# A change to a kernel

A Trainium2 kernel in Tile for eight cores. Each change is traced through the code before it is run; then its result is given, and at the end why.

## The inputs

From the reference program:

~~~python
D_MODEL = 1024
BATCH = 1
SEQ = 1024
DEPTH = 2
N_META = 16
BLOCK = 128
MLA_HEADS = 4
Q_LORA = 256
KV_LORA = 256
QK_NOPE = 128
QK_ROPE = 64
QK_HEAD = QK_NOPE + QK_ROPE
V_HEAD = 128
MLA_WIDTH = MLA_HEADS * V_HEAD
RET_HEADS = 4
RET_HEAD = 128
RET_WIDTH = RET_HEADS * RET_HEAD
MIX_WIDTH = MLA_WIDTH + RET_WIDTH
IN_SIZES = (Q_LORA, KV_LORA, QK_ROPE, RET_WIDTH, RET_WIDTH, RET_WIDTH, RET_WIDTH)
N_IN = sum(IN_SIZES)
D_FF = -(-(8 * D_MODEL) // (3 * 256)) * 256
ROPE_BASE = 10000.0
EPS = 1e-6
NEG_INF = -1e30
kernel_name = "hybrid_mla_retention_swiglu"
_drawn_inputs = setup_float32
def setup_float32(seed: int = 0) -> dict:
    key = jax.random.key(0)
    ks = jax.random.split(key, 20)
    def w(k, shape, fan_in):
        return jax.random.normal(k, shape, jnp.float32) * fan_in ** -0.5
    def gain(k, shape):
        return 1.0 + 0.02 * jax.random.normal(k, shape, jnp.float32)
    return {
        "x": jax.random.normal(ks[0], (BATCH, SEQ, D_MODEL), jnp.float32),
        "meta_tokens": jax.random.normal(ks[1], (N_META, D_MODEL), jnp.float32),
        "attn_norm_g": gain(ks[2], (DEPTH, D_MODEL)),
        "w_in": w(ks[3], (DEPTH, D_MODEL, N_IN), D_MODEL),
        "q_a_norm_g": gain(ks[4], (DEPTH, Q_LORA)),
        "w_q_b": w(ks[5], (DEPTH, Q_LORA, MLA_HEADS * QK_HEAD), Q_LORA),
        "kv_a_norm_g": gain(ks[6], (DEPTH, KV_LORA)),
        "w_kv_b": w(ks[7], (DEPTH, KV_LORA, MLA_HEADS * (QK_NOPE + V_HEAD)), KV_LORA),
        "q_norm_g": gain(ks[8], (DEPTH, QK_HEAD)),
        "k_norm_g": gain(ks[9], (DEPTH, QK_HEAD)),
        "mla_out_norm_g": gain(ks[10], (DEPTH, MLA_WIDTH)),
        "ret_norm_g": gain(ks[11], (DEPTH, RET_WIDTH)),
        "ret_norm_b": 0.02 * jax.random.normal(ks[12], (DEPTH, RET_WIDTH), jnp.float32),
        "w_out": w(ks[13], (DEPTH, MIX_WIDTH, D_MODEL), MIX_WIDTH),
        "ffn_norm_g": gain(ks[14], (DEPTH, D_MODEL)),
        "w_gate_up": w(ks[15], (DEPTH, D_MODEL, 2 * D_FF), D_MODEL),
        "w_down": w(ks[16], (DEPTH, D_FF, D_MODEL), D_FF),
    }
def setup_float32(seed=0):
    import zlib
    import numpy as np
    out = dict(_drawn_inputs(seed))
    spreads = {}
    factors = {'q_a_norm_g': 4.605,
     'q_norm_g': 4.995,
     'k_norm_g': 4.458,
     'mla_out_norm_g': 3.331,
     'ret_norm_g': 6.061,
     'ret_norm_b': 5.621,
     'ffn_norm_g': 3.393}
    for name, (base, spread) in spreads.items():
        noise = np.random.default_rng([zlib.crc32(name.encode()), seed]).standard_normal(out[name].shape)
        drawn = base * np.exp(spread * noise) if base else spread * noise
        out[name] = __import__('jax').numpy.asarray(drawn.astype(out[name].dtype))
    for name, factor in factors.items():
        out[name] = (out[name] * factor).astype(out[name].dtype)
    return out
def setup_inputs():
    return {k: jnp.asarray(v).astype(jnp.bfloat16) for k, v in setup_float32(0).items()}
~~~

## The kernel

This version passes the check below. Parts that the changes do not touch are left out, as marked.

~~~python
import ml_dtypes
import numpy as np
import concourse.bass as bass
import concourse.tile as tile
from concourse import mybir
F32 = mybir.dt.float32
BF = mybir.dt.bfloat16
FH = mybir.dt.float16
ACT = mybir.ActivationFunctionType
ALU = mybir.AluOpType
AX = mybir.AxisListType
ALL = ("core_a", "core_b", "hbm")
GROUPS = [list(range(8))]
T = 130
# ... lines 15 to 18 left out
def host_tables():
# ... lines 20 to 24 left out
    rope = np.zeros((8, 128, 4, T), np.float32)
    mask = np.zeros((8, 128, 1024), np.float32)
# ... lines 27 to 32 left out
    for c in range(8):
# ... lines 34 to 36 left out
        rope[c, :, 0] = np.tile(np.cos(am).T, (4, 1))
        rope[c, :, 1] = np.tile(np.sin(am).T, (4, 1))
        rope[c, :, 2] = np.tile(np.cos(ar).T, (2, 1))
        rope[c, :, 3] = np.tile(np.sin(ar).T, (2, 1))
        q = 128 * c + np.arange(128)
        mask[c] = np.where(q[:, None] >= np.arange(1024)[None], 0.0, NEG)
# ... lines 43 to 53 left out
    t["rope"] = rope.reshape(8 * 128, 4 * T)
    t["mask"] = mask.reshape(8 * 128, 1024).astype(ml_dtypes.bfloat16)
    t["percore"] = np.concatenate([coef, mmask, mdec], 2).reshape(8 * 128, 164)
    d = idx[None, :] - idx[:, None]
    dec = np.stack([np.where(d >= 0, np.exp(np.maximum(d, 0) * lg[h]), 0.0) * ks for h in range(4)], 1)
    xi = np.broadcast_to(np.stack([np.exp((idx + 1) * lg[h]) for h in range(4)])[None], (128, 4, 128))
# ... lines 60 to 66 left out
    t["cst"] = np.concatenate([a.reshape(128, -1) for a in (dec, xi, zeta, zm, reph)], 1).astype(np.float16)
    def rot(D, n):
        m = np.zeros((128, 128))
        for b in range(n):
            for i in range(D // 2):
                m[b * D + i, b * D + i + D // 2] = -1.0
                m[b * D + i + D // 2, b * D + i] = 1.0
        return m
    r64, r128 = rot(64, 2), rot(128, 1)
# ... lines 76 to 88 left out
def kernel(tc, ins, outs):
    nc = tc.nc
    V, S, G, P, SY = nc.vector, nc.scalar, nc.gpsimd, nc.tensor, nc.sync
    tabs = {k: nc.inline_tensor(np.ascontiguousarray(v), name="tab_" + k) for k, v in host_tables().items()}
    out = outs[0]
    pid = G.partition_id()
    from contextlib import ExitStack
    with ExitStack() as st:
        cp = st.enter_context(tc.sbuf_pool(name="cst", bufs=1))
        wp = st.enter_context(tc.sbuf_pool(name="wts", bufs=1))
# ... lines 99 to 109 stand in the diff
        def bc(ap, shape):
            return ap.to_broadcast(list(shape))
        st.enter_context(tc.manual_schedule(engines={mybir.EngineType.PE, mybir.EngineType.Activation, mybir.EngineType.DVE, mybir.EngineType.SP}))
        ones = cp.tile([128, 768], BF, name="ones")
        S.dma_start(out=ones[:], in_=tabs["ones"][:, :])
        xt = act("xt", [128, 1024], BF)
        SY.dma_start(out=xt[:], in_=ins["x"][0])
# ... lines 117 to 121 left out
        def warm(n):
            pw = mm([128, 512])
            for i in range(n):
                P.matmul(pw[:], dum[:, 0:128], dum[:], start=True, stop=True)
        ga1 = cp.tile([16, 128], BF, name="ga1")
        SY.dma_start(out=ga1[:], in_=ins["attn_norm_g"].rearrange("l (k p) -> (l k) p", p=128))
        mt = act("mt", [2, 1024], BF)
        S.dma_start(out=mt[:], in_=ins["meta_tokens"][:, :])
        S.preload_act_table_set("natural_log_exp_and_others")
        rope = cp.tile([128, 4, T], F32, name="rope")
        G.dma_start(out=rope[:].rearrange("p a t -> p (a t)"), in_=tabs["rope"][bass.ds(pid * 128, 128), :])
        ga2 = cp.tile([12, 256], BF, name="ga2")
        V.memset(ga2[:], 0.0)
        gb = cp.tile([40, 128], BF, name="gb")
        off = {"k_norm_g": 8, "q_norm_g": 10}
        S.dma_start(out=ga2[0:4, 0:128], in_=ins["kv_a_norm_g"].rearrange("l (k p) -> (l k) p", p=128))
        SY.dma_start(out=ga2[8:10, 0:192], in_=ins["k_norm_g"][:, :])
        mats = cp.tile([128, 640], FH, name="mats")
        S.dma_start(out=mats[:], in_=tabs["mats"][:, :])
        pc = cp.tile([128, 164], F32, name="pc")
        G.dma_start(out=pc[:], in_=tabs["percore"][bass.ds(pid * 128, 128), :])
        mask = cp.tile([128, 1024], BF, name="mask")
        G.dma_start(out=mask[:], in_=tabs["mask"][bass.ds(pid * 128, 128), :])
        S.dma_start(out=ga2[4:8, 0:128], in_=ins["q_a_norm_g"].rearrange("l (k p) -> (l k) p", p=128))
        S.dma_start(out=ga2[10:12, 0:192], in_=ins["q_norm_g"][:, :])
        cst = cp.tile([128, 1544], FH, name="cst")
        r = 0
        for n, k in (("mla_out_norm_g", 8), ("ret_norm_g", 8), ("ret_norm_b", 8), ("ffn_norm_g", 16)):
            G.dma_start(out=gb[r:r + k, :], in_=ins[n].rearrange("l (k p) -> (l k) p", p=128))
# ... lines 151 to 154 left out
        o1024, o256, o1 = [ones[:, 128 * i:128 * i + 128] for i in range(3)]
        opar = [ones[:, 384 + 128 * i:512 + 128 * i] for i in range(2)]
        identb = ones[:, 640:768]
        dec = cst[:, 0:512]
        xi = cst[:, 512:1024]
# ... lines 160 to 175 left out
        def gains(nm, g_, n, w_=1):
            gf = cp.tile([128, w_, n], F32, name=nm + "f")
            pg = mm([128, w_, n], BF)
            for i in range(w_):
                P.transpose(pg[:, i], g_[:, 128 * i:128 * i + 128], identb[0:n, 0:n])
            V.tensor_copy(out=gf[:], in_=pg[:])
            return gf[:].rearrange("p w n -> p (w n)")
        def diags(a, b):
            for i in range(a, b):
                V.tensor_scalar(diag[:, i, :], ident, pc[:, i:i + 1], None, op0=ALU.mult)
# ... lines 186 to 193 left out
        V.tensor_copy(out=h[:, 0:4, 0:128], in_=pst[0][:])
        S.copy(h[:, 4:8, 0:128], pst[1][:])
        V.tensor_copy(out=h[:, :, 128:130], in_=psm[:])
        GN = gains("ga1", ga1, 16)
        def ring(name, shape, tag="ring", bufs=7):
            return wp.tile(list(shape), BF, name=name, tag=tag, bufs=bufs)
        queue = []
        def wdma(out, in_):
            d = SY.dma_start(out=out, in_=in_)
            queue.append(d)
# ... lines 204 to 206 left out
        def wload(l):
            w = {}
            win = ins["w_in"][l].rearrange("(k p) n -> p k n", p=128)
            wa = wp.tile([128, 8, 576], BF, name="wa", tag="wa", bufs=1)
            wdma(wa[:, :, 256:576], win[:, :, 256:576])
            wkv = wp.tile([128, 2, 1024], BF, name="wkv", tag="wkv", bufs=1)
            wdma(wkv[:], ins["w_kv_b"][l].rearrange("(k p) n -> p k n", p=128))
            wdma(wa[:, :, 0:256], win[:, :, 0:256])
            wq = wp.tile([128, 2, 768], BF, name="wq", tag="wq", bufs=1)
            w["a"], w["kv"], w["q"] = wa, wkv, wq
            for i, nm in ((1, "rk"), (2, "rv"), (0, "rq"), (3, "rg")):
# ... lines 218 to 248 left out
        def powm(o, i, eps):
            S.activation(o, i, ACT.Ln, bias=epsc[:, 0:1] if eps == EPS else epsc[:, 1:2])
            S.activation(o, o, ACT.Exp, scale=-0.5)
        GRP = ((0, 3), (3, 3), (6, 2))
        class Norm:
            def __init__(self, gain, TT):
                self.gain, self.TT = gain, TT
                self.hg = act("hg", [128, 8, T], F32)
# ... lines 257 to 268 stand in the diff
            def finish(self):
                TT = self.TT
                warm(4)
                hn = act("hn", [128, 8, T], FH)
                rs = act("rs", [128, T], F32)
                powm(rs[:, 0:TT], self.ps[:, 0:TT], EPS)
                for a in range(0, 6, 2):
                    V.tensor_tensor(hn[:, a:a + 2, 0:TT], self.hg[:, a:a + 2, 0:TT],
                                    bc(rs[:, 0:TT].unsqueeze(1), [128, 2, TT]), op=ALU.mult)
                for k in (6, 7):
                    V.scalar_tensor_tensor(hn[:, k, 0:TT], h[:, k, 0:TT], self.gain[:, k:k + 1], rs[:, 0:TT], op0=ALU.mult, op1=ALU.mult)
                return hn
        def lin(ps, w, c0, n, src, t0, t1):
            for k in range(8):
                P.matmul(ps, w[:, k, c0:c0 + n], src[:, k, t0:t1], start=k == 0, stop=k == 7)
        na = Norm(GN[:, 0:8], T)
# ... lines 285 to 291 stand in the diff
        for l in range(2):
            first = l == 0
            TQ = T if first else 128
            hn = na.finish()
# ... lines 296 to 304 stand in the diff
                    for i in range(2):
                        lin(two(pb, j, TT)[:, i], w_[nm_], 256 * j + 128 * i, 128, hn, 0, TT)
            sqk = act("sqk", [128, 3, T], BF)
            sqq = act("sqq", [128, 2, T], BF)
            ckn = act("ckn", [128, 2, T], FH)
# ... lines 310 to 315 left out
            msend = act("msend", [2, 2, 512], FH)
            mvsend = act("mvsend", [2, 512], FH)
            rk_ = act("rk_", [128, 4, T], F32)
            sqn = act("sqn", [128, 4, T], BF)
            rqn = act("rqn", [128, 4, T], F32)
            sqn2 = act("sqn2", [128, 4, T], BF)
# ... lines 322 to 326 left out
            kh = act("kh", [128, 4, T], FH)
            qh = act("qh", [128, 4, T], FH)
# ... lines 329 to 331 left out
            for i in range(2):
                lin(pkv[:, i, :], w["a"], 256 + 128 * i, 128, hn, 0, T)
            lin(pkv[0:64, 2, :], w["a"], 512, 64, hn, 0, T)
            S.activation(sqk[:, 0:2, :], pkv[:, 0:2, :], ACT.Square)
            if first:
                V.tensor_copy(out=ga2[:, 192:256], in_=ga2[:, 128:192])
                GA = gains("ga2", ga2, 12, 2)
            V.tensor_scalar(kpe[:], pkv[0:64, 2, :], GA[0:64, 12 + ko + l:13 + ko + l], None, op0=ALU.mult)
            pcq = mm([128, 2, T])
            for i in range(2):
                lin(pcq[:, i, 0:TQ], w["a"], 128 * i, 128, hn, 0, TQ)
# ... lines 343 to 346 left out
            S.activation(sqk[0:64, 2, :], pkv[0:64, 2, :], ACT.Square)
            S.activation(sqq[:, :, 0:TQ], pcq[:, :, 0:TQ], ACT.Square)
            for k in range(2):
                V.scalar_tensor_tensor(ckn[:, k, :], pkv[:, k, :], GA[:, 2 * l + k:2 * l + k + 1], rkv[:], op0=ALU.mult, op1=ALU.mult)
            prd = mm([128, 2, T])
            P.matmul(prd[:, 0, :], dupT[0:64, :], kpe[:], start=True, stop=True)
            P.matmul(prd[:, 1, :], rdupT[0:64, :], kpe[:], start=True, stop=True)
# ... lines 354 to 360 stand in the diff
                linear(w, "rk", T, (0,), prk)
            pss2 = mm([128, T])
            for k in range(2):
                P.matmul(pss2[:, 0:TQ], o256, sqq[:, k, 0:TQ], start=k == 0, stop=k == 1)
            powm(rq_[:, 0:TQ], pss2[:, 0:TQ], EPS)
# ... lines 366 to 371 stand in the diff
                    hh = 2 * j + i
                    for k in range(2):
                        P.matmul(two(pk, j, T)[:, i], w["kv"][:, k, hh * 256:hh * 256 + 128], ckn[:, k, :], start=k == 0, stop=k == 1)
                S.activation(sqn[:, 2 * j:2 * j + 2, :], two(pk, j, T), ACT.Square)
            wv = w["kv"][:, :, :].rearrange("p k (h c) -> p k h c", h=4)
# ... lines 377 to 379 left out
            for j in range(2):
                psk = mm([128, 2, T])
                for i in range(2):
                    P.matmul(psk[:, i, :], o1, sqn[:, 2 * j + i, :], start=True, stop=False)
                    P.matmul(psk[:, i, :], o1[0:64, :], sqk[0:64, 2, :], start=False, stop=True)
                powm(rk_[:, 2 * j:2 * j + 2, :], psk[:], 192 * EPS)
                V.scalar_tensor_tensor(ksend[:, j, 0:2, :], two(pk, j, T), GA[:, ko + l:ko + l + 1],
                                       rk_[:, 2 * j:2 * j + 2, :], op0=ALU.mult, op1=ALU.mult)
                for p_ in range(2):
                    sl = slice(64 * p_, 64 * p_ + 64)
                    V.tensor_tensor(ksend[sl, j, 2, :], krr[sl, :], rk_[sl, 2 * j + p_, :], op=ALU.mult)
            S.copy(vsend[:], pv[:])
# ... lines 392 to 394 left out
            S.copy(mvsend[:], pvm[:])
            with tc.collective(replica_groups=GROUPS, shared_outs=[KT[:], VA[:], mallv[:]], sems=4, stream="kv") as cc:
                inc = []
                for j in range(2):
                    inc.append(cc.remote_dma_broadcast_einops(KT[:, j].rearrange("p r a t -> p r (a t)"),
# ... lines 400 to 402 left out
                inc.append(cc.remote_dma_broadcast_einops(VA[:], vsend[:], remote_sem=cc.sems[2], repeat="R p f -> S p R f"))
# ... lines 404 to 411 left out
            S.activation(sqr[:, :, 0:TQ], pqr[:, :, 0:TQ], ACT.Square)
            pq = big([128, 2, 512])
            for j in range(2):
                for i in range(2):
                    hh = 2 * j + i
# ... lines 417 to 423 stand in the diff
                pr = mm([128, 2, T])
                for i in range(2):
                    P.matmul(pr[:, i, 0:TT], r128T, src[:, 2 * j + i, 0:TT], start=True, stop=True)
                return pr
            def rope_out(o, ps, pr, j, TT, eng):
                t1 = act("t1", [128, 2, T], F32, bufs=2)
                t2 = act("t2", [128, 2, T], F32, bufs=2)
# ... lines 431 to 437 stand in the diff
            for j in range(2):
                psq = mm([128, 2, T])
                for i in range(2):
                    P.matmul(psq[:, i, 0:TQ], o1, sqn2[:, 2 * j + i, 0:TQ], start=True, stop=False)
                    P.matmul(psq[:, i, 0:TQ], opar[i], sqr[:, j, 0:TQ], start=False, stop=True)
                powm(rqn[:, 2 * j:2 * j + 2, 0:TQ], psq[:, :, 0:TQ], 192 * EPS)
            linear(w, "rv", T, (0,), prv)
            S.copy(rv16[:, 0:2, :], two(prv, 0, T))
            for j in range(2):
                V.scalar_tensor_tensor(qn[:, 2 * j:2 * j + 2, 0:TQ], two(pq, j, TQ), GA[:, qo + l:qo + l + 1],
                                       rqn[:, 2 * j:2 * j + 2, 0:TQ], op0=ALU.mult, op1=ALU.mult)
            for p_ in range(2):
                sl = slice(64 * p_, 64 * p_ + 64)
                V.scalar_tensor_tensor(qr16[sl, :, 0:TQ], pqr[sl, :, 0:TQ], GA[sl, 12 + qo + l:13 + qo + l], rqn[sl, p_::2, 0:TQ],
# ... lines 452 to 457 stand in the diff
            for i in range(4):
                P.transpose(pkt[:, i, :], kh[:, i, 0:128], ident)
            if first:
                V.tensor_copy(out=zeta[:], in_=cst[:, 1024:1032])
            V.tensor_tensor(kz[:], pkt[:], bc(zeta[:, 0:4].unsqueeze(2), [128, 4, 128]), op=ALU.mult)
            pv2 = mm([128, 4, 128], FH)
            for i in range(4):
                P.transpose(pv2[:, i, :], rv16[:, i, 0:128], ident)
            S.copy(rv[:], pv2[:])
            pm = mm([2, 8, 128], FH)
# ... lines 468 to 481 stand in the diff
                i2 = cc.remote_dma_broadcast_einops(UA[:], usend[:], remote_sem=cc.sems[1], repeat="R p f -> S p R f")
# ... lines 483 to 488 stand in the diff
            t1 = act("t1", [128, 2, T], F32, bufs=2)
            t2 = act("t2", [128, 2, T], F32, bufs=2)
            V.tensor_tensor(t1[:, :, 0:TQ], qr16[:, :, 0:TQ], bc(rope[:, 0:1, 0:TQ], [128, 2, TQ]), op=ALU.mult)
            V.tensor_tensor(t2[:, :, 0:TQ], prt[:, :, 0:TQ], bc(rope[:, 1:2, 0:TQ], [128, 2, TQ]), op=ALU.mult)
# ... lines 493 to 533 stand in the diff
            smm = act("smm", [128, 4, 16], F32)
            nb = act("nb", [128, 4], F32)
            ssum = act("ssum", [128, 8], F32)
            oss = act("oss", [128, 8], F32)
            y = act("y", [128, 8, T], FH)
            hd = {}
            def metascores():
# ... lines 541 to 544 left out
                V.tensor_reduce(mx[:], psm_[:], axis=AX.X, op=ALU.max)
                S.copy(smm[:], psm_[:])
            def scores(hh):
                pS = big([128, 1024])
                for a in range(2):
# ... lines 550 to 559 stand in the diff
                S.activation(pmz2[:, hh % 2, 0:16], smm[:, hh, :], ACT.Exp, bias=nb[:, hh:hh + 1], scale=sc, accum_out=ssum[:, 4 + hh:5 + hh])
                s_ = ssum[:, hh:hh + 1]
                hd["P", hh] = pr_
            def turn(hh):
                pT = mm([128, 8, 128], FH)
                for i in range(8):
                    P.transpose(pT[:, i, :], hd["P", hh][:, 128 * i:128 * i + 128], ident)
                P.transpose(hd["X"][:, hh, :], pmz2[:, hh % 2, :], ident)
                pt = act("pt", [128, 8, 128], FH, bufs=2)
                V.tensor_copy(out=pt[:], in_=pT[:])
                ptm = act("ptm", [128, 128], FH, bufs=2)
                V.tensor_copy(out=ptm[:], in_=hd["X"][:, hh, :])
                hd["T", hh] = (pt, ptm)
            def values(hh):
                pt, ptm = hd["T", hh]
                po = hd["O"][:, hh, :]
                P.matmul(po, ptm[:], mallv[:, 128 * hh:128 * hh + 128], start=True, stop=False)
                for i in range(8):
                    P.matmul(po, pt[:, i, :], VA[:, i, 128 * hh:128 * hh + 128], start=False, stop=i == 7)
            def rms_rows(po_, l2, ss, nm):
                junk = act("osq", [128, 128], BF)
                S.activation(junk[:], po_, ACT.Square, scale=128.0 ** -0.5, accum_out=ss)
                S.activation(ss, ss, ACT.Ln, bias=l2)
                S.activation(ss, ss, ACT.Exp, scale=-0.5)
                o = act(nm, [128, 128], FH, bufs=2)
                V.tensor_scalar(o[:], po_, ss, None, op0=ALU.mult)
                return o
            def onorm(hh):
                s_ = ssum[:, hh:hh + 1]
                V.tensor_tensor(s_, s_, ssum[:, 4 + hh:5 + hh], op=ALU.add)
                V.tensor_scalar(oss[:, 4 + hh:5 + hh], s_, s_, EPS, op0=ALU.mult, op1=ALU.mult)
                hd["N", hh] = rms_rows(hd["O"][:, hh, :], oss[:, 4 + hh:5 + hh], oss[:, hh:hh + 1], "on")
            def yout(hh):
                P.transpose(hd["X"][:, 4 + hh, :], hd["N", hh][:], ident)
                S.activation(y[:, hh, 0:128], hd["X"][:, 4 + hh, :], ACT.Copy, scale=GB[:, mo + hh:mo + hh + 1])
            def stack(src, nm):
                ps = mm([128, 128])
                for hh in range(4):
                    P.matmul(ps[:], reph[:, 128 * hh:128 * hh + 128], src[:, 128 * hh:128 * hh + 128], start=hh == 0, stop=hh == 3)
                b = act(nm, [128, 128], FH)
                V.tensor_copy(out=b[:], in_=ps[:])
                return b
            def gnorm(po_, nh, nm):
# ... lines 603 to 609 left out
                V.scalar_tensor_tensor(mv[:, 0:nh, 0], mv[:, 0:nh, 0], -1.0, mv[:, 0:nh, 1], op0=ALU.mult, op1=ALU.mult)
                o = act(nm, [128, 4, 128], FH)
                for i in range(nh):
                    S.activation(o[:, i, :], po_[:, i, :], ACT.Identity, scale=mv[:, i, 1:2], bias=mv[:, i, 0:1])
                return o
            def metastate():
                kmz = act("kmz", [128, 4, 128], FH)
                for i in range(4):
                    V.tensor_scalar(kmz[:, i, :], mall[:, 0, 128 * i:128 * i + 128], zeta[:, 4 + i:5 + i], None, op0=ALU.mult)
                pu0 = mm([128, 4, 128])
                for i in range(4):
                    P.matmul(pu0[:, i, :], kmz[:, i, :], mall[:, 1, 128 * i:128 * i + 128], start=True, stop=True)
                u0 = act("u0", [128, 4, 128], FH)
                S.copy(u0[:], pu0[:])
                return u0
            def state(u0):
                pst_ = mm([128, 4, 128])
                for i in range(4):
                    P.matmul(pst_[:, i, :], diag[:, i, :], u0[:, i, :], start=True, stop=False)
                    for c in range(8):
                        P.matmul(pst_[:, i, :], diag[:, 4 * c + 4 + i, :], UA[:, c, 128 * i:128 * i + 128], start=False, stop=c == 7)
                sst = act("sst", [128, 4, 128], FH)
                S.copy(sst[:], pst_[:])
                return sst
# ... lines 634 to 639 left out
            def yret(orn):
# ... lines 641 to 644 left out
                V.tensor_tensor(tt[:], prT[:], sg[:, :, 0:128], op=ALU.mult)
                V.tensor_tensor(y[:, 4:8, 0:128], tt[:], sgb[:, :, 0:128], op=ALU.add)
            def mq_scores():
                for i, src in enumerate((qn, qrz, qh)):
                    G.tensor_copy(out=qmz[:, i, :, 0:2], in_=src[:, :, 128:130])
                qm = [qmz[:, i].rearrange("p h i -> p (h i)") for i in range(3)]
                pm_ = mm([128, 4, 16])
                for hh in range(4):
                    P.matmul(pm_[:, hh, :], qm[0], KT[:, hh // 2, :, hh % 2, 128:130], start=True, stop=False)
                    P.matmul(pm_[:, hh, :], qm[1], KT[:, hh // 2, :, 2, 128:130], start=False, stop=True)
                smq = act("smq", [128, 64], F32)
                mq = act("mq", [128, 2], F32)
                V.tensor_tensor(smq[:], pm_[:].rearrange("p h k -> p (h k)"), mmask, op=ALU.add)
                V.tensor_reduce(mq[:, 0:1], smq[:], axis=AX.X, op=ALU.max)
                V.tensor_scalar(mq[:, 1:2], mq[:, 0:1], -sc, None, op0=ALU.mult)
                sume = act("sume", [128, 3], F32)
                S.activation(sz[:, 0, 0:64], smq[:], ACT.Exp, bias=mq[:, 1:2], scale=sc, accum_out=sume[:, 0:1])
                V.tensor_scalar(sume[:, 1:2], sume[:, 0:1], sume[:, 0:1], EPS, op0=ALU.mult, op1=ALU.mult)
                hd["vst"] = stack(mallv, "vst")
                return qm, sume
            def mq_ret(qm):
                pkm = mm([128, 4, 128], FH)
                for i in range(4):
                    P.transpose(pkm[:, i, :], mall[:, 0, 128 * i:128 * i + 128], ident)
                kmT = act("kmT", [128, 4, 16], FH)
                V.tensor_copy(out=kmT[:], in_=pkm[:, :, 0:16])
                hd["rst"] = stack(mall[:, 1], "rst")
                prm = mm([128, 64])
                P.matmul(prm[:], qm[2], kmT[:].rearrange("p h k -> p (h k)"), start=True, stop=True)
                V.tensor_tensor(sz[:, 1, 0:64], prm[:], mdec, op=ALU.mult)
            def mq_out():
                pzt = mm([128, 2, 128], FH)
                for i in range(2):
                    P.transpose(pzt[:, i, :], sz[:, i, :], ident)
                szt = act("szt", [128, 2, 128], FH)
                V.tensor_copy(out=szt[:], in_=pzt[:])
                pom = mm([128, 2, 128])
                P.matmul(pom[:, 0, :], szt[:, 0, :], hd["vst"][:], start=True, stop=True)
                P.matmul(pom[:, 1, :], szt[:, 1, :], hd["rst"][:], start=True, stop=True)
                return pom
            def mq_norm(pom, sume):
                onm = rms_rows(pom[:, 0, :], sume[:, 1:2], sume[:, 2:3], "onm")
                orm = gnorm(pom[:, 1:2, :], 1, "orm")
                return onm, orm
            def mq_y(onm, orm):
                pmT = mm([128, 2, 128], FH)
                P.transpose(pmT[:, 0, :], onm[:], ident)
                P.transpose(pmT[:, 1, :], orm[:, 0, :], ident)
                v0 = pmT[:, 0, :].rearrange("p (h i) -> p h i", h=4)
                v1 = pmT[:, 1, :].rearrange("p (h i) -> p h i", h=4)
                V.tensor_tensor(y[:, 0:4, 128:130], v0[:, :, 0:2], bc(GB[:, mo:mo + 4].unsqueeze(2), [128, 4, 2]), op=ALU.mult)
                tm = act("tm", [128, 4, 2], F32)
                V.tensor_tensor(tm[:], v1[:, :, 0:2], sg[:, :, 128:130], op=ALU.mult)
# ... lines 698 to 746 stand in the diff
                    for k in ks:
# ... lines 748 to 766 stand in the diff
                pg = mm([128, 2, T])
                pu_ = mm([128, 2, T])
                for j in range(2):
                    lin(pg[:, j, 0:TQ], w["g%d" % i], 128 * j, 128, hf, 0, TQ)
                for j in range(2):
                    lin(pu_[:, j, 0:TQ], w["g%d" % i], 256 + 128 * j, 128, hf, 0, TQ)
                th = act("th", [128, 2, T], F32, bufs=2)
                last_tanh = S.activation(th[:, :, 0:TQ], pg[:, :, 0:TQ], ACT.Tanh, scale=0.5)
                tg = act("tg", [128, 2, T], F32, bufs=2)
                V.scalar_tensor_tensor(tg[:, :, 0:TQ], th[:, :, 0:TQ], 1.0, pg[:, :, 0:TQ], op0=ALU.add, op1=ALU.mult)
                V.tensor_tensor(aa[:, 2 * i:2 * i + 2, 0:TQ], pu_[:, :, 0:TQ], tg[:, :, 0:TQ], op=ALU.mult)
            if first:
                pre = S.preload_act_table_set("natural_log_exp_and_others")
                tc.add_manual_dep(pre.ins, last_tanh.ins.name, mybir.DependencyInfo(mybir.DependencyClass.NoSync, mybir.DependencyReason.DATA),
                                  reason="table order")
                w2 = wload(1)
                na = Norm(GN[:, 8:16], T)
                pg3 = acc3()
                def down(g, ks):
                    o0, n = GRP[g]
                    for k in ks:
# ... lines 788 to 796 stand in the diff
                    down(g, range(16, 22))
                    V.scalar_tensor_tensor(h[:, o0:o0 + n, :], pg3[g][:, 0:n, :], 0.5, h[:, o0:o0 + n, :], op0=ALU.mult, op1=ALU.add)
# ... lines 799 to 804 stand in the diff
        hT = act("hT", [128, 1024], F32)
        for a in range(2):
            pf = mm([128, 4, 128])
# ... lines 808 to 815 stand in the diff
            for k in ks:
                P.matmul(pd[q], aa[:, k, 0:128], w["d%d" % (k // 4)][:, k % 4, 256 * q:256 * q + 256], start=k == 0, stop=k == 21)
        for k in range(16):
            for q in range(4):
                down2(q, range(k, k + 1))
        for q in range(4):
            down2(q, range(16, 22))
            V.scalar_tensor_tensor(om[:, q, :], pd[q], 0.5, hT[:, 256 * q:256 * q + 256], op0=ALU.mult, op1=ALU.add)
        evs = [ev[q // 2][:, q % 2] for q in range(4)]
        with tc.collective(replica_groups=GROUPS, shared_outs=evs, sems=4, stream="o") as cc:
            inc = [cc.remote_dma_broadcast_einops(evs[q], om[:, q, :], remote_sem=cc.sems[q], repeat="R p f -> S p R f") for q in range(4)]
# ... lines 827 to 830 left out
~~~

## The check

Each version is built for the chip and then run in the instruction-level simulator with its race detector on. The run must end, and the outputs must be finite and agree with the reference within bounds. A version can fail by a data race, a semaphore race, a deadlock, NaN or inf, wrong values, a read of memory that it has not written, or a refusal by the build. The simulator fills memory that was never written with NaN and refuses most reads of bytes that still belong to an earlier tile. Tile gives a tile its slot at its first write; tiles of one tag take their slots in the order in which the code first writes them, while other ready work may be reordered; a deadlock over slots is found when the kernel is built. The race detector takes semaphore waits and drains, with what follows from them, as order. Queue order serves between TensorE's matmuls and transposes, except in the row-tile case below; on another engine it does not order a compute instruction's write after an earlier compute instruction's read, whatever the distance. It also counts as data races, when nothing orders them, two engines on one PSUM bank and 32-partition quadrant, reads included; two matmuls from different row tiles of one tiling mode into one bank and quadrant; and two Pool instructions in which different Q7 cores both read or both write the same 16 partitions, the cores being counted from each operand's start partition. A wait on an engine's compute instruction covers its earlier compute instructions. Most reads of SBUF or PSUM bytes last written under another tensor's name are refused, padding included.

## Change 1, to the kernel above

~~~diff
--- before.py
+++ after.py
@@ -99,11 +99,12 @@
         ap_ = st.enter_context(tc.sbuf_pool(name="act", bufs=1))
         pp = st.enter_context(tc.psum_pool(name="ps", bufs=1))
         def mm(shape=(128, 512), dt=F32, n=None):
-            return pp.tile(list(shape), dt, name="mm", tag="mm", bufs=4)
+            return pp.tile(list(shape), dt, name="mm", tag="mm", bufs=6)
         def big(shape, dt=F32):
-            return pp.tile(list(shape), dt, name="big", tag="big", bufs=2)
+            return pp.tile(list(shape), dt, name="big", tag="big", bufs=1)
         SH = {"kh16": ("x16", 2), "rv16": ("x16", 2), "qh16": ("x16", 2), "rk_": ("rn", 1), "rqn": ("rn", 1), "sqn": ("sqn", 1),
-              "sqn2": ("sqn", 1), "xt": ("b2k", 2), "mt": ("b2k", 2), "sq": ("b2k", 2), "om": ("b2k", 2), "hT": ("hg", 1), "identf": ("on", 2)}
+              "sqn2": ("sqn", 1), "xt": ("b2k", 2), "mt": ("b2k", 2), "sq": ("b2k", 2), "om": ("b2k", 2), "hT": ("hg", 1), "identf": ("on", 2),
+              "sS0": ("aa", 1), "sS1": ("hg", 1)}
         def act(name, shape, dt, bufs=1):
             tag, bufs = SH.get(name, (name, bufs))
             return ap_.tile(list(shape), dt, name=name, tag=tag, bufs=bufs)
@@ -257,12 +258,12 @@
                 self.sq = act("sq", [128, 8, T], BF)
                 self.ps = None
             def feed(self, a, n):
-                TT = self.TT
-                S.activation(self.sq[:, a:a + n, 0:TT], h[:, a:a + n, 0:TT], ACT.Square)
+                S.activation(self.sq[:, a:a + n, 0:self.TT], h[:, a:a + n, 0:self.TT], ACT.Square)
+            def sums(self, a, n):
                 if self.ps is None:
                     self.ps = mm([128, T])
                 for k in range(a, a + n):
-                    P.matmul(self.ps[:, 0:TT], o1024, self.sq[:, k, 0:TT], start=k == 0, stop=k == 7)
+                    P.matmul(self.ps[:, 0:self.TT], o1024, self.sq[:, k, 0:self.TT], start=k == 0, stop=k == 7)
             def scale(self, a, n, eng):
                 eng.tensor_tensor(self.hg[:, a:a + n, 0:self.TT], h[:, a:a + n, 0:self.TT],
                                 bc(self.gain[:, a:a + n].unsqueeze(2), [128, n, self.TT]), op=ALU.mult)
@@ -285,7 +286,8 @@
         w = wload(0)
         na.feed(0, 4)
         na.feed(4, 4)
-        warm(3)
+        na.sums(0, 4)
+        na.sums(4, 4)
         na.scale(0, 3, V)
         na.scale(3, 3, V)
         S.dma_start(out=cst[:], in_=tabs["cst"][:, :])
@@ -296,9 +298,18 @@
             KT = wp.tile([128, 2, 8, 3, T], FH, name="KT", tag="kt", bufs=1)
             VA = wp.tile([128, 8, 512], FH, name="VA", tag="vu", bufs=2)
             UA = wp.tile([128, 8, 512], FH, name="UA", tag="vu", bufs=2)
+            if first:
+                dg = iter(range(0, 36, 3))
+            def diag_step():
+                if first:
+                    i = next(dg, None)
+                    if i is not None:
+                        diags(i, i + 3)
             ko, qo = off["k_norm_g"], off["q_norm_g"]
             go, bo = off["ret_norm_g"] + 4 * l, off["ret_norm_b"] + 4 * l
             def two(t, j, TT):
+                if isinstance(t, list):
+                    return t[j][:, :, 0:TT]
                 return t[:, j, 0:2 * T].rearrange("p (a t) -> p a t", a=2)[:, :, 0:TT]
             def linear(w_, nm_, TT, js, pb):
                 for j in js:
@@ -354,7 +365,8 @@
             for i in range(2):
                 V.tensor_tensor(kr[:, i, :], prd[:, i, :], rope[:, i, :], op=ALU.mult)
             V.tensor_tensor(krr[:], kr[:, 0, :], kr[:, 1, :], op=ALU.add)
-            prk = big([128, 2, 512])
+            diag_step()
+            prk = [mm([128, 2, T])]
             if first:
                 warm(2)
             else:
@@ -366,6 +378,7 @@
             for k in range(2):
                 V.scalar_tensor_tensor(cqn[:, k, 0:TQ], pcq[:, k, 0:TQ], GA[:, 4 + 2 * l + k:5 + 2 * l + k], rq_[:, 0:TQ],
                                        op0=ALU.mult, op1=ALU.mult)
+            diag_step()
             pk = big([128, 2, 512])
             for j in range(2):
                 for i in range(2):
@@ -417,7 +430,10 @@
                     for k in range(2):
                         P.matmul(two(pq, j, TQ)[:, i], w["q"][:, k, hh * 128:hh * 128 + 128], cqn[:, k, 0:TQ], start=k == 0, stop=k == 1)
                 S.activation(sqn2[:, 2 * j:2 * j + 2, 0:TQ], two(pq, j, TQ), ACT.Square)
+            prk.append(mm([128, 2, T]))
             linear(w, "rk", T, (0, 1) if first else (1,), prk)
+            diag_step()
+            diag_step()
             for j in range(2):
                 S.copy(kh16[:, 2 * j:2 * j + 2, :], two(prk, j, T))
             def rot(src, j, TT):
@@ -431,7 +447,7 @@
                 V.tensor_tensor(t1[:, :, 0:TT], ps, bc(rope[:, 2:3, 0:TT], [128, 2, TT]), op=ALU.mult)
                 V.tensor_tensor(t2[:, :, 0:TT], pr[:, :, 0:TT], bc(rope[:, 3:4, 0:TT], [128, 2, TT]), op=ALU.mult)
                 eng.tensor_tensor(o[:, 2 * j:2 * j + 2, 0:TT], t1[:, :, 0:TT], t2[:, :, 0:TT], op=ALU.add)
-            prv = big([128, 2, 512])
+            prv = [mm([128, 2, T]), mm([128, 2, T])]
             for j in range(2):
                 pr = rot(kh16, j, T)
                 rope_out(kh, two(prk, j, T), pr, j, T, V)
@@ -452,6 +468,8 @@
                                        op0=ALU.mult, op1=ALU.mult)
             linear(w, "rv", T, (1,), prv)
             S.copy(rv16[:, 2:4, :], two(prv, 1, T))
+            diag_step()
+            diag_step()
             kz = act("kz", [128, 4, 128], FH)
             rv = act("rv", [128, 4, 128], FH)
             pkt = mm([128, 4, 128], FH)
@@ -468,14 +486,12 @@
             for i in range(4):
                 P.transpose(pm[:, i, :], kh[:, i, 128:130], ident)
                 P.transpose(pm[:, 4 + i, :], rv16[:, i, 128:130], ident)
-            S.copy(msend[:].rearrange("p a f -> p (a f)"), pm[:].rearrange("p a f -> p (a f)"))
-            prq = big([128, 2, 512])
-            linear(w, "rq", TQ, (0,), prq)
             pu = mm([128, 4, 128])
             for i in range(4):
                 P.matmul(pu[:, i, :], kz[:, i, :], rv[:, i, :], start=True, stop=True)
             usend = act("usend", [128, 512], FH)
             S.copy(usend[:], pu[:].rearrange("p a f -> p (a f)"))
+            S.copy(msend[:].rearrange("p a f -> p (a f)"), pm[:].rearrange("p a f -> p (a f)"))
             with tc.collective(replica_groups=GROUPS, shared_outs=[mall[:], UA[:]], sems=2, stream="u") as cc:
                 i1 = cc.remote_dma_broadcast_einops(mall[0:16].rearrange("p a f -> p (a f)"), msend[:].rearrange("p a f -> p (a f)"),
                                                     remote_sem=cc.sems[0], repeat="R p f -> S (R p) f")
@@ -483,6 +499,7 @@
                 cc.wait_inc(cc.sems[0], i1, acquire=[mall[:]])
                 cc.wait_inc(cc.sems[1], i2, acquire=[UA[:]])
             fload(l, w)
+            diag_step()
             prt = mm([128, 2, T])
             for j in range(2):
                 P.matmul(prt[:, j, 0:TQ], r64T, qr16[:, j, 0:TQ], start=True, stop=True)
@@ -493,41 +510,47 @@
             for p_ in range(2):
                 sl = slice(64 * p_, 64 * p_ + 64)
                 V.tensor_tensor(qrz[sl, p_::2, 0:TQ], t1[sl, :, 0:TQ], t2[sl, :, 0:TQ], op=ALU.add)
-            linear(w, "rq", TQ, (1,), prq)
+            diag_step()
+            if first:
+                GB = gains("gb", gb, 40)
             qh16 = act("qh16", [128, 4, T], FH)
-            for j in range(2):
-                S.copy(qh16[:, 2 * j:2 * j + 2, 0:TQ], two(prq, j, TQ))
-            prg = big([128, 2, 512])
-            linear(w, "rg", TQ, (0,), prg)
-            for j in range(2):
-                pr = rot(qh16, j, TQ)
-                rope_out(qh, two(prq, j, TQ), pr, j, TQ, V)
             qx = act("qx", [128, 4, 128], FH)
-            G.tensor_tensor(qx[:], qh[:, :, 0:128], xi.rearrange("p (h t) -> p h t", h=4), op=ALU.mult)
-            linear(w, "rg", TQ, (1,), prg)
             sg = act("sg", [128, 4, T], F32)
             sgb = act("sgb", [128, 4, T], F32)
-            for j in range(2):
-                V.tensor_scalar(sg[:, 2 * j:2 * j + 2, 0:TQ], two(prg, j, TQ), -40.0, None, op0=ALU.max)
-            if first:
-                GB = gains("gb", gb, 40)
-                diags(0, 36)
-            def silu_gate():
-                for j in range(2):
-                    th = act("th", [128, 2, T], F32, bufs=2)
-                    sj = sg[:, 2 * j:2 * j + 2, 0:TQ]
-                    S.activation(th[:, :, 0:TQ], sj, ACT.Exp, scale=-1.0)
-                    S.activation(th[:, :, 0:TQ], th[:, :, 0:TQ], ACT.Ln, bias=1.0)
-                    S.activation(th[:, :, 0:TQ], th[:, :, 0:TQ], ACT.Exp, scale=-1.0)
-                    G.tensor_tensor(sj, th[:, :, 0:TQ], sj, op=ALU.mult)
-                G.tensor_tensor(sgb[:, :, 0:TQ], sg[:, :, 0:TQ], bc(GB[:, bo:bo + 4].unsqueeze(2), [128, 4, TQ]), op=ALU.mult)
-                G.tensor_tensor(sg[:, :, 0:TQ], sg[:, :, 0:TQ], bc(GB[:, go:go + 4].unsqueeze(2), [128, 4, TQ]), op=ALU.mult)
-            silu_gate()
-            psr = mm([128, 4, 128])
-            for i in range(4):
-                P.matmul(psr[:, i, :], kh[:, i, 0:128], qh[:, i, 0:128], start=True, stop=True)
             srt = act("srt", [128, 4, 128], FH)
-            V.tensor_tensor(srt[:], psr[:], dec.rearrange("p (h t) -> p h t", h=4), op=ALU.mult)
+            def rq_lin(j):
+                ps = mm([128, 2, T])
+                for i in range(2):
+                    lin(ps[:, i, 0:TQ], w["rq"], 256 * j + 128 * i, 128, hn, 0, TQ)
+                S.copy(qh16[:, 2 * j:2 * j + 2, 0:TQ], ps[:, :, 0:TQ])
+            def rq_rot(j):
+                pr = rot(qh16, j, TQ)
+                t1 = act("t1", [128, 2, T], F32, bufs=2)
+                t2 = act("t2", [128, 2, T], F32, bufs=2)
+                V.tensor_tensor(t1[:, :, 0:TQ], qh16[:, 2 * j:2 * j + 2, 0:TQ], bc(rope[:, 2:3, 0:TQ], [128, 2, TQ]), op=ALU.mult)
+                V.tensor_tensor(t2[:, :, 0:TQ], pr[:, :, 0:TQ], bc(rope[:, 3:4, 0:TQ], [128, 2, TQ]), op=ALU.mult)
+                V.tensor_tensor(qh[:, 2 * j:2 * j + 2, 0:TQ], t1[:, :, 0:TQ], t2[:, :, 0:TQ], op=ALU.add)
+                G.tensor_tensor(qx[:, 2 * j:2 * j + 2], qh[:, 2 * j:2 * j + 2, 0:128], xi.rearrange("p (h t) -> p h t", h=4)[:, 2 * j:2 * j + 2],
+                                op=ALU.mult)
+            def rg_lin(j):
+                ps = mm([128, 2, T])
+                for i in range(2):
+                    lin(ps[:, i, 0:TQ], w["rg"], 256 * j + 128 * i, 128, hn, 0, TQ)
+                V.tensor_scalar(sg[:, 2 * j:2 * j + 2, 0:TQ], ps[:, :, 0:TQ], -40.0, None, op0=ALU.max)
+            def silu_gate(j):
+                th = act("th", [128, 2, T], F32, bufs=2)
+                sj = sg[:, 2 * j:2 * j + 2, 0:TQ]
+                S.activation(th[:, :, 0:TQ], sj, ACT.Exp, scale=-1.0)
+                S.activation(th[:, :, 0:TQ], th[:, :, 0:TQ], ACT.Ln, bias=1.0)
+                S.activation(th[:, :, 0:TQ], th[:, :, 0:TQ], ACT.Exp, scale=-1.0)
+                G.tensor_tensor(sj, th[:, :, 0:TQ], sj, op=ALU.mult)
+                G.tensor_tensor(sgb[:, 2 * j:2 * j + 2, 0:TQ], sj, bc(GB[:, bo + 2 * j:bo + 2 * j + 2].unsqueeze(2), [128, 2, TQ]), op=ALU.mult)
+                G.tensor_tensor(sj, sj, bc(GB[:, go + 2 * j:go + 2 * j + 2].unsqueeze(2), [128, 2, TQ]), op=ALU.mult)
+            def inner():
+                psr = mm([128, 4, 128])
+                for i in range(4):
+                    P.matmul(psr[:, i, :], kh[:, i, 0:128], qh[:, i, 0:128], start=True, stop=True)
+                V.tensor_tensor(srt[:], psr[:], dec.rearrange("p (h t) -> p h t", h=4), op=ALU.mult)
             sc = float(192.0 ** 0.5)
             mo = off["mla_out_norm_g"] + 4 * l
             mx = act("mx", [128, 4], F32)
@@ -550,10 +573,11 @@
                     P.matmul(pS[:, 512 * a:512 * a + 512], qn[:, hh, 0:128], KT[:, hh // 2, 4 * a:4 * a + 4, hh % 2, 0:128], start=True, stop=False)
                     P.matmul(pS[:, 512 * a:512 * a + 512], qrz[:, hh, 0:128], KT[:, hh // 2, 4 * a:4 * a + 4, 2, 0:128], start=False, stop=True)
                 mh = act("mh", [128, 1], F32, bufs=2)
-                V.tensor_tensor_reduce(out=pS[:], in0=pS[:], in1=mask[:], scale=1.0, scalar=mx[:, hh:hh + 1], op0=ALU.add, op1=ALU.max,
+                sS = act("sS%d" % (hh % 2), [128, 1024], F32)
+                V.tensor_tensor_reduce(out=sS[:], in0=pS[:], in1=mask[:], scale=1.0, scalar=mx[:, hh:hh + 1], op0=ALU.add, op1=ALU.max,
                                        accum_out=mh[:])
                 V.tensor_scalar(nb[:, hh:hh + 1], mh[:], -sc, None, op0=ALU.mult)
-                hd["S", hh] = pS
+                hd["S", hh] = sS
             def probs(hh):
                 pr_ = act("pr_", [128, 1024], FH, bufs=2)
                 S.activation(pr_[:], hd["S", hh][:], ACT.Exp, bias=nb[:, hh:hh + 1], scale=sc, accum_out=ssum[:, hh:hh + 1])
@@ -698,49 +722,58 @@
                 V.tensor_tensor(y[:, 4:8, 128:130], tm[:], sgb[:, :, 128:130], op=ALU.add)
             metascores()
             scores(0)
+            rq_lin(0)
+            rq_lin(1)
+            rq_rot(0)
+            rq_rot(1)
+            probs(0)
             scores(1)
-            probs(0)
-            if first:
-                qm, sume = mq_scores()
+            diag_step()
             hd["X"] = mm([128, 8, 128], FH)
             hd["O"] = mm([128, 4, 128])
             turn(0)
+            rg_lin(0)
             probs(1)
             scores(2)
             values(0)
+            onorm(0)
+            silu_gate(0)
             turn(1)
-            onorm(0)
+            rg_lin(1)
+            inner()
             probs(2)
             scores(3)
-            u0 = metastate()
             values(1)
             yout(0)
-            if first:
-                mq_ret(qm)
+            onorm(1)
+            silu_gate(1)
+            if first:
+                qm, sume = mq_scores()
             turn(2)
-            onorm(1)
             probs(3)
-            sst = state(u0)
+            u0 = metastate()
             values(2)
             yout(1)
+            onorm(2)
+            if first:
+                mq_ret(qm)
+            sst = state(u0)
+            turn(3)
+            values(3)
+            if first:
+                pom = mq_out()
             orn = cross(sst)
-            turn(3)
-            onorm(2)
-            values(3)
             yout(2)
+            onorm(3)
+            if first:
+                onm, orm = mq_norm(pom, sume)
             yret(orn)
             if first:
-                pom = mq_out()
-                onorm(3)
-                onm, orm = mq_norm(pom, sume)
-            else:
-                onorm(3)
+                mq_y(onm, orm)
             def acc3():
-                pa, pb = big([128, 2, 512]), big([128, 2, 512])
-                return [(pa[:, 0], pa[:, 1], pb[:, 0])[g][:, 0:3 * T].rearrange("p (a t) -> p a t", a=3) for g in range(3)]
+                return [mm([128, 3, T]) for g in range(3)]
             nf = Norm(GB[:, off["ffn_norm_g"] + 8 * l:off["ffn_norm_g"] + 8 * l + 8], TQ)
             pg3 = acc3()
-            order = (4, 5, 6, 7, 0, 1, 2, 3)
             def wout(ks, gs=(0, 1, 2)):
                 for g in gs:
                     o0, n = GRP[g]
@@ -748,19 +781,21 @@
                         for i in range(n):
                             oc = o0 + i
                             wt = w["o0"][:, k - 4] if k >= 4 else w["o1"][:, k]
-                            P.matmul(pg3[g][:, i, 0:TQ], wt[:, 128 * oc:128 * oc + 128], y[:, k, 0:TQ], start=k == 4 and i == 0, stop=k == 3 and i == n - 1)
-            if first:
-                mq_y(onm, orm)
-            wout(order[0:4])
-            wout(order[4:7])
+                            P.matmul(pg3[g][:, i, 0:TQ], wt[:, 128 * oc:128 * oc + 128], y[:, k, 0:TQ], start=k == 4 and i == 0,
+                                     stop=k == 3 and i == n - 1)
+            wout((4, 5, 6, 7))
+            wout((0, 1, 2))
+            yout(3)
             warm(2)
-            yout(3)
             for g, (o0, n) in enumerate(GRP):
-                wout(order[7:8], (g,))
+                wout((3,), (g,))
                 V.tensor_tensor(h[:, o0:o0 + n, 0:TQ], h[:, o0:o0 + n, 0:TQ], pg3[g][:, 0:n, 0:TQ], op=ALU.add)
                 nf.feed(o0, n)
                 if g < 2:
                     nf.scale(o0, n, (G, V)[g])
+            warm(3)
+            for o0, n in GRP:
+                nf.sums(o0, n)
             hf = nf.finish()
             aa = act("aa", [128, 22, T], BF)
             for i in range(11):
@@ -788,9 +823,7 @@
                         for i in range(n):
                             P.matmul(pg3[g][:, i, :], w["d%d" % (k // 4)][:, k % 4, 128 * (o0 + i):128 * (o0 + i) + 128], aa[:, k, :],
                                      start=k == 0 and i == 0, stop=k == 21 and i == n - 1)
-                for g in range(3):
-                    down(g, range(1))
-                for k in range(1, 16):
+                for k in range(16):
                     for g in range(3):
                         down(g, range(k, k + 1))
                 for g, (o0, n) in enumerate(GRP):
@@ -799,6 +832,10 @@
                     na.feed(o0, n)
                     if g < 2:
                         na.scale(o0, n, (G, V)[g])
+                    if g:
+                        na.sums(*GRP[g - 1])
+                warm(3)
+                na.sums(*GRP[2])
                 w = w2
         identf = act("identf", [128, 128], F32)
         V.tensor_copy(out=identf[:], in_=identb)
@@ -808,8 +845,7 @@
             for k in range(4):
                 P.transpose(pf[:, k, :], h[:, 4 * a + k, 0:128], identf[:])
             S.copy(hT[:, 512 * a:512 * a + 512], pf[:].rearrange("p a f -> p (a f)"))
-        pds = [big([128, 2, 512]), big([128, 2, 512])]
-        pd = [pds[q // 2][:, q % 2, 0:256] for q in range(4)]
+        pd = [mm([128, 256])[:] for q in range(4)]
         ev = [wp.tile([128, 2, 8, 256], BF, name="ev0", tag="wa", bufs=1), wp.tile([128, 2, 8, 256], BF, name="ev1", tag="vu", bufs=2)]
         om = act("om", [128, 4, 256], BF)
         def down2(q, ks):
~~~

### Trace

1. Hunks in order.
- Pools: `mm` goes from 4 to 6 bufs and `big` from 2 to 1. `sS0` joins tag `aa`, `sS1` joins tag `hg`.
- `Norm`: `feed` keeps the squares, and the new `sums` holds the o1024 matmuls. The first norm calls `sums` in place of `warm(3)`.
- Layer head: the iterator `dg`, `diag_step`, and `two` accepting a list.
- `prk` and `prv` become lists of `mm` tiles. `diag_step` calls are spread about.
- `msend` copy moves after `usend`; `prq` is removed.
- `rq`, `rg` and the gate become per-half functions. `GB` moves earlier and `diags(0, 36)` is deleted.
- `scores` writes SBUF `sS`, which `probs` reads.
- The attention sequence is reordered.
- `acc3` returns three `mm` tiles. `wout` order, `sums` calls, the down loop and `pd` change.

2. PSUM space. A `mm` tile is at most 2048 bytes, one bank, so six banks. `big` is 1024 fp32 = 4096 bytes, two banks, once. The sum is 8 banks of 8, which fits.

3. Does one `big` slot close a cycle? The first writes go pk, pq, pS(0) to pS(3). pk is last read by the `ksend` products, written before pq's first matmul. pq is last read by the `qn` products, before `scores(0)`. Each pS is read only by `tensor_tensor_reduce` in its own `scores`, since `probs` takes `hd["S", hh] = sS`. Every release precedes the next first write in code order, so no wait points forward.

4. Do the six `mm` slots suffice? After the `rk` linear the long-lived tiles are prk[0], prk[1] and pqr; `rot` adds one. `rope_out` frees prk before prv[0] is first written, beside pqr and psq. Later X and O stay, leaving four slots: turn's pT, rg's ps, `psr` and the meta tiles come singly, with pom the only one held across `cross`. At `wout` the holders are X and three pg3, then `warm`: five; `nf.sums` opens ps after X's last read in `yout(3)`. In the down stage three pg3, ps and `warm` make five. At the end pd takes four. Lines 634 to 639 (`cross`) are unseen, but no printed step exceeds six.

5. Accumulation groups. Skill page "PSUM — Partial Sum Buffer" says a first matmul clears the has_written bits of its whole bank over the quadrants it writes. In `linear` each half i runs k=0..7 to its end before i=1 starts, so clearing bits costs nothing. In `wout` each group has its own bank; only k == 4, i == 0 starts, and `wout((4, 5, 6, 7))` comes first. k=3, i=n-1 stops. In `down` k=0, i=0 starts. `sums` starts at k=0 and stops at k=7 over (0,3), (3,3), (6,2). These are right.

6. Shared SBUF slots. `sS0` is 4096 bytes; `aa` is 22*130*2 = 5720. `sS1` is 4096; `hg` is 8*130*4 = 4160. No growth. Is an old tile still read? `na.finish` reads hg before `scores(1)`, and nf.hg is first written in `nf.scale` after `probs(3)`. `aa` of layer 0 is read by `down` before layer 1's `sS0`. `scores(2)` rewrites sS0 after `probs(0)`; `scores(3)` rewrites sS1 after `probs(1)`. Closed by that call order.

7. Operands in the moved code. `rq_rot` reads qh16, written by `rq_lin` of the same j before it. The Pool ops in `silu_gate` and `qx` take only SBUF tiles, so they never touch PSUM. `GB` is made before any `silu_gate` or `yout`. `mq_scores` reads qn, qrz and qh after `rq_rot(1)`; `mq_out` needs `vst` and `rst`, set by `mq_scores` and `mq_ret` earlier. `inner` follows `rq_rot(1)`.

8. Who now writes `diag`? The old line `diags(0, 36)` wrote blocks 0 to 35. It is deleted. The writer now is `diag_step`: `dg = iter(range(0, 36, 3))` has twelve items, 0, 3, ..., 33, and each call takes one: `diags(i, i + 3)`. Twelve calls are therefore needed.

9. Count the calls. After `krr`: one (blocks 0-2). After `cqn`: one (3-5). After `linear(w, "rk", ...)`: two (6-11). After the second `rv16` copy: two (12-17). After `fload(l, w)`: one (18-20). After `qrz`: one (21-23). After `scores(1)`: one (24-26). Total nine, none of them in a loop inside the layer. The name is new, so the left-out unchanged lines cannot call it. In layer 1 `if first:` makes each call empty.

10. Is the missing tail read? `state` uses `diag[:, i, :]` for 0 to 3, then `diag[:, 4 * c + 4 + i, :]`. At i=0: c=0 reads block 4; c=5 reads 24, written; c=6 reads 28; c=7 reads 32. At i=3, c=5 reads 27 and c=7 reads 35. Blocks 27 to 35 have no writer on the printed lines. `state(u0)` runs in layer 0 on every core, and as a matmul stationary operand all 128 columns are loaded. The coefficient may well be zero for some cores, but the bytes are read regardless.

11. Could another call fill them? Lines 186 to 193, after `def diags`, are left out; any call there would make the old `diags(0, 36)` redundant, and nothing printed shows one. The `diag` allocation is unseen too. On the printed lines the blocks stay unwritten.

12. Remaining places. `msend` copied after `usend` still precedes its broadcast. `pd` as `mm([128, 256])[:]` is one bank per q, so interleaving q over k keeps the groups apart. `down` from k=0 merely joins two loops.

13. Weighing. Slot order, banks and accumulation hold. The certain fault is the count: nine steps cover 27 of 36 diag blocks, and layer 0's `state` will read the other nine on any schedule. The forecast is a read of never-written memory; the same bytes, filled with NaN, could otherwise surface as NaN downstream.

Verdict before the run: it reads memory that it has not written, or goes out of bounds (chance of passing: 6 in 100).

### Result

The version read memory that it had not written, or went out of bounds.

~~~text
concourse.bass_interp.WorkerFailure: Worker process crashed during simulation: 1 (exit code 1), 2 (exit code 1), 4 (exit code 1), 5 (exit code 1), 7 (exit code 1), 8 (exit code 1)
Worker 1 raised RuntimeError: Attempt to read data for sbuf tensor diag_157 (id: 26) accessed memory that's uninitialized
(The other workers' errors are in this exception's `raised`, and on stderr.)
~~~

## Trying a fix

Steps 8 to 10 found it: `Attempt to read data for sbuf tensor diag_157` is `state` reading blocks 27 to 35, beyond what nine `diag_step()` calls write. A repair must cover 36 blocks; four per call gives 9 * 4 = 36 and keeps the calls spread as the change placed them.

~~~diff
--- before.py
+++ after.py
@@ -300,10 +300,10 @@
             UA = wp.tile([128, 8, 512], FH, name="UA", tag="vu", bufs=2)
             if first:
-                dg = iter(range(0, 36, 3))
+                dg = iter(range(0, 36, 4))
             def diag_step():
                 if first:
                     i = next(dg, None)
                     if i is not None:
-                        diags(i, i + 3)
+                        diags(i, i + 4)
             ko, qo = off["k_norm_g"], off["q_norm_g"]
             go, bo = off["ret_norm_g"] + 4 * l, off["ret_norm_b"] + 4 * l
~~~

The nine calls now take 0, 4, ..., 32 and write blocks 0 to 35 before `state(u0)`; the last call, after `scores(1)`, writes 32 to 35. Nothing is allocated, so PSUM and SBUF totals stay the same. The count has no slack, but all nine calls run in layer 0. What remains is a second fault hidden by the early stop: races in the reordered attention, where `cross` and some other lines are left out. The printed order shows none. Chance of passing: 83 in 100.

The patched version passed the check.

The run confirms the count: nine calls of four blocks fill all 36, so the patch cures the fault. It adds no order, and gives up only the three-block step: each call now issues four block writes, and the calls stay where the change put them. No printed place shows the same slip. The pass also leaves no second fault in the reordered attention that the check can see; the patched version was not run on a chip.

## Why change 1 failed

The deciding rule is the check's: a matmul's read of memory that was never written is refused, and a block counts as unwritten whatever coefficient it would have held. Before the change the single line `diags(0, 36)` protected every read in `state`, because it covered the whole index range before attention began.

A chip would be harmed too: by the code, leftover SBUF bytes would enter the state sum as weights. That is not run.

The trace in hindsight. The forecast before the first run was right, and by the real cause. Steps 8 to 10 decided it, and their counts hold.

Step 4 is false twice. "X and three pg3, then `warm`: five": `yout(3)` reads X last, before `warm(2)`, so at most four are live. "three pg3, ps and `warm` make five": ps opens after the reads of pg3[0] and pg3[1], and `warm(3)` after that of pg3[2], so the down stage holds at most three. Both overcount, and six slots still suffice. Its `psq` beside prv[0] is loose in the same way: `powm` reads both `psq` tiles before `linear(w, "rv", T, (0,), prv)` first writes prv[0].

Step 4 left `cross` open, and step 11 left open whether lines 186 to 193 fill the tail. The failing run settles the latter: no hidden call fills it. The failing run also got past the build, which settles the slot doubt; the patched version, which alters only the step, settles the bank doubts as far as the check goes.

To carry over. When one loop that fills a table is split into steps called from scattered places, multiply the calls that run before the first read by the step and compare with one more than the highest index read. Nothing raises when the calls are too few, because the iterator is simply left unfinished; the default of None in `next(dg, None)` only makes surplus calls empty.
